# A change to a kernel

A Trainium2 kernel in raw Bass. Each change is traced through the code before it is run; then its result is given, and at the end why.

## The inputs

From the reference program:

~~~python
D_MODEL = 1024
BATCH = 1
SEQ = 512
DEPTH = 2
N_MIXERS = 2
N_SSD_LAYERS = (DEPTH + 1) // 2
N_ATTN_LAYERS = DEPTH // 2
SSD_EXPAND = 2
SSD_D_INNER = SSD_EXPAND * D_MODEL
SSD_HEADDIM = 64
SSD_HEADS = SSD_D_INNER // SSD_HEADDIM
SSD_D_STATE = 128
SSD_GROUPS = 8
SSD_HPG = SSD_HEADS // SSD_GROUPS
SSD_CONV = 5
SSD_CHUNK = 128
SSD_GN = SSD_GROUPS * SSD_D_STATE
SSD_CONV_DIM = SSD_D_INNER + 2 * SSD_GN
SSD_IN_DIM = SSD_D_INNER + SSD_CONV_DIM + 2 * SSD_HEADS
ATTN_HEADS = 8
ATTN_HEAD_DIM = 64
ATTN_V_HEAD = 2 * ATTN_HEAD_DIM
ATTN_QK_DIM = ATTN_HEADS * 2 * ATTN_HEAD_DIM
ATTN_V_DIM = ATTN_HEADS * ATTN_V_HEAD
ATTN_IN_DIM = 2 * ATTN_QK_DIM + 2 * ATTN_V_DIM
Q_BLOCK = 128
REL_BUCKETS = 32
REL_MAX_DIST = 128
RMS_EPS = 1e-6
kernel_name = "bidir_hybrid_ssd_diffattn_trunk"
_drawn_inputs = setup_inputs
def setup_inputs(seed: int = 0) -> dict:
    key = jax.random.key(seed)
    ks = jax.random.split(key, 20)
    f32 = jnp.float32
    nrm = lambda k, shape, scale: jax.random.normal(k, shape, f32) * scale
    NS, NA = N_SSD_LAYERS, N_ATTN_LAYERS
    x = jax.random.normal(ks[0], (BATCH, SEQ, D_MODEL), f32)
    norm_w = 1.0 + nrm(ks[1], (DEPTH, D_MODEL), 0.1)
    ssd_w_in = nrm(ks[2], (NS, D_MODEL, SSD_IN_DIM), D_MODEL ** -0.5)
    ssd_conv_w = nrm(ks[3], (NS, SSD_CONV, SSD_CONV_DIM), SSD_CONV ** -0.5)
    ssd_conv_b = nrm(ks[4], (NS, SSD_CONV_DIM), 0.02)
    dt0 = jnp.exp(jax.random.uniform(ks[5], (NS, 2, SSD_HEADS), f32)
                  * (math.log(0.1) - math.log(0.001)) + math.log(0.001))
    ssd_dt_bias = dt0 + jnp.log(-jnp.expm1(-dt0))
    ssd_a_log = jnp.log(jax.random.uniform(ks[6], (NS, 2, SSD_HEADS), f32, 1.0, 16.0))
    ssd_d = 1.0 + nrm(ks[7], (NS, SSD_HEADS), 0.1)
    ssd_norm_w = 1.0 + nrm(ks[8], (NS, SSD_D_INNER), 0.1)
    ssd_w_out = nrm(ks[9], (NS, SSD_D_INNER, D_MODEL), SSD_D_INNER ** -0.5)
    attn_w_in = nrm(ks[10], (NA, D_MODEL, ATTN_IN_DIM), D_MODEL ** -0.5)
    attn_q_norm = 1.0 + nrm(ks[11], (NA, ATTN_HEAD_DIM), 0.1)
    attn_k_norm = 1.0 + nrm(ks[12], (NA, ATTN_HEAD_DIM), 0.1)
    attn_lambda = nrm(ks[13], (NA, 4, ATTN_HEAD_DIM), 0.1)
    attn_subln = 1.0 + nrm(ks[14], (NA, ATTN_V_HEAD), 0.1)
    attn_w_out = nrm(ks[15], (NA, ATTN_V_DIM, D_MODEL), ATTN_V_DIM ** -0.5)
    rel_bias = nrm(ks[16], (REL_BUCKETS, ATTN_HEADS), 0.5)
    return {"x": x, "norm_w": norm_w,
            "ssd_w_in": ssd_w_in, "ssd_conv_w": ssd_conv_w, "ssd_conv_b": ssd_conv_b,
            "ssd_dt_bias": ssd_dt_bias, "ssd_a_log": ssd_a_log, "ssd_d": ssd_d,
            "ssd_norm_w": ssd_norm_w, "ssd_w_out": ssd_w_out,
            "attn_w_in": attn_w_in, "attn_q_norm": attn_q_norm, "attn_k_norm": attn_k_norm,
            "attn_lambda": attn_lambda, "attn_subln": attn_subln, "attn_w_out": attn_w_out,
            "rel_bias": rel_bias}
def setup_inputs(seed=0):
    import zlib
    import numpy as np
    out = dict(_drawn_inputs(seed))
    spreads = {}
    factors = {'attn_q_norm': 3.129, 'attn_k_norm': 3.475, 'attn_lambda': 8.0}
    for name, (base, spread) in spreads.items():
        noise = np.random.default_rng([zlib.crc32(name.encode()), seed]).standard_normal(out[name].shape)
        drawn = base * np.exp(spread * noise) if base else spread * noise
        out[name] = __import__('jax').numpy.asarray(drawn.astype(out[name].dtype))
    for name, factor in factors.items():
        out[name] = (out[name] * factor).astype(out[name].dtype)
    return out
~~~

## The kernel

This version passes the check below. Parts that the changes do not touch are left out, as marked.

~~~python
import math
from contextlib import ExitStack
from typing import NamedTuple
import numpy as np
import concourse.bass as bass
from concourse import mybir
F32 = mybir.dt.float32
F32R = mybir.dt.float32r
ALU = mybir.AluOpType
ACT = mybir.ActivationFunctionType
AXX = mybir.AxisListType.X
ds = bass.ds
P = 128
L = 512
NC = L // P
D = 1024
KT = D // P
EPS = 1e-6
RING = 4
AHEAD = 3
HEADS, HD, N = 32, 64, 128
GROUPS = 8
HPG = HEADS // GROUPS
GW = HPG * HD
DI = HEADS * HD
COL_X, COL_B, COL_C, COL_DT = DI, 2 * DI, 2 * DI + GROUPS * N, 2 * DI + 2 * GROUPS * N
TAPS = 5
CT = (DI + 2 * GROUPS * N) // P
GT = DI // P
SLOTS = 6
UNITS_SSD = GROUPS * SLOTS
# ... lines 32 to 35 left out
U_O1 = UNITS_SSD
U_AT = U_O1 + UNITS_O1
U_O2 = U_AT + AH * UPH
U_END = U_O2 + 2 * (AH // 2)
O2_UNITS = ((0, 0), (0, 1), (0, 2), (1, 0), (1, 1), (1, 2), (0, 3), (1, 3))
# ... lines 41 to 48 stand in the diff
    per: int
    c: int
# ... lines 51 to 77 left out
def build(nc, x, norm_w, ssd_w_in, ssd_conv_w, ssd_conv_b, ssd_dt_bias, ssd_a_log, ssd_d,
# ... lines 79 to 81 left out
    with stack:
        def sb(name, shape, dt=F32, where=stack):
            return where.enter_context(nc.sbuf_tensor(name, shape, dt))
        def sem(name):
            return stack.enter_context(nc.semaphore(name))
# ... lines 87 to 91 left out
        par = sb("par", [P, PC_END])
        ident = sb("ident", [P, P])
        upto = sb("upto", [P, P])
        from_ = sb("from_", [P, P])
        ones = sb("ones", [P, P])
        expo = sb("expo", [P, 16])
        small = sb("small", [P, 64])
        ssd = ExitStack()
        gT = sb("gT", [P, GT, L], F32, ssd)
        rows = sb("rows", [P, 2 * HPG, L], F32, ssd)
        x_nat = sb("x_nat", [P, NC, GW], F32, ssd)
        x_dec = sb("x_dec", [P, 2, NC - 1, GW], F32, ssd)
        B_nat = sb("B_nat", [P, NC, N], F32, ssd)
        below = sb("below", [P, 2, P], F32, ssd)
        BT = sb("BT", [P, L], F32, ssd)
# ... lines 107 to 119 stand in the diff
        dec2 = sb("dec2", [P, 2, 2, HEADS], F32, ssd)
        bias64 = sb("bias64", [P, 2, 2 * HEADS], F32, ssd)
        ssd.close()
        att = ExitStack()
        oT_hi = sb("oT_hi", [P, AH, L], F32R, att)
# ... lines 125 to 148 left out
        bank = [stack.enter_context(nc.psum_tensor(f"bank{i}", [P, L], F32)) for i in range(8)]
        acs_rows = nc.dram_tensor("acs_rows", (2 * HEADS, L), F32).ap()
        bias_rows = nc.dram_tensor("bias_rows", (AH, 2 * L), F32).ap()
        x_in = [sem(f"x_in{i}") for i in range(NC)]
        par_in, par_in_p, bc_in, dtw_in, rel_in = sem("par_in"), sem("par_in_p"), sem("bc_in"), sem("dtw_in"), sem("rel_in")
        consts, par_fix, par_t, par_done = sem("consts"), sem("par_fix"), sem("par_t"), sem("par_done")
        ss_done, ms_done, rstd_done, hn_nat = sem("ss_done"), sem("ms_done"), sem("rstd_done"), sem("hn_nat")
        hn_t, hn_hi_done, hn_done = sem("hn_t"), sem("hn_hi_done"), sem("hn_done")
        dtw_hi, dtw_lo, dt_mm = sem("dtw_hi"), sem("dtw_lo"), sem("dt_mm")
        dt_sb, dt_t = sem("dt_sb"), sem("dt_t")
        sp_v, sp_a = sem("sp_v"), sem("sp_a")
        acs_mm, acs_sb, acs_t, rows_sb, rows_out = (sem("acs_mm"), sem("acs_sb"), sem("acs_t"),
                                                    sem("rows_sb"), sem("rows_out"))
        bias_f, bias_out = sem("bias_f"), sem("bias_out")
# ... lines 163 to 175 stand in the diff
        h_ss, h_ms, h_rstd, hT_done, hT_hi, hT_lo = (
            sem("h_ss"), sem("h_ms"), sem("h_rstd"), sem("hT_done"), sem("hT_hi"), sem("hT_lo"))
        bias_in = [sem(f"bias_in{i}") for i in range(2)]
        qkvz_in, qk_sqd, qk_ms, qk_rs, qk_ready, tqk_done, qk_hi, qk_lo = (
            sem("qkvz_in"), sem("qk_sqd"), sem("qk_ms"), sem("qk_rs"), sem("qk_ready"), sem("tqk_done"),
            sem("qk_hi"), sem("qk_lo"))
        v_hi_done, v_lo_done, ztan_done, zsub_done, gate_done = (
            sem("v_hi_done"), sem("v_lo_done"), sem("ztan_done"), sem("zsub_done"), sem("gate_done"))
        s_done, smax, e_done, a_done, t_done, at_hi, at_lo, pv_done = (
            sem("s_done"), sem("smax"), sem("e_done"), sem("a_done"), sem("t_done"), sem("at_hi"),
            sem("at_lo"), sem("pv_done"))
        o_copied, o_back = sem("o_copied"), sem("o_back")
        o_in, o_sqd, o_ms, o_rs, og_done, ot_done, ot_hi, ot_lo = (
            sem("o_in"), sem("o_sqd"), sem("o_ms"), sem("o_rs"), sem("og_done"), sem("ot_done"),
# ... lines 190 to 192 left out
        class Own:
# ... lines 194 to 199 left out
            def enter(self, m, per):
                self.first, self.per, self.off = self.n, per, m * per
            def leave(self, trips):
                assert self.n - self.first == self.per, self.n - self.first
                self.n, self.off = self.first + trips * self.per, 0
# ... lines 205 to 213 left out
        stage = x_nat[:, :, :].rearrange("p c w -> p (c w)")
        xs = rows[:, :, :].rearrange("p a b -> p (a b)").rearrange("p (c n) -> p c n", c=NC)
        gT_flat = gT[:, :, :].rearrange("p t n -> p (t n)")
        junk = [gT_flat[:, c * D:(c + 1) * D] for c in range(NC)]
        cw = ssd_conv_w[0].rearrange("k (t c) -> (k t) c", c=P)
# ... lines 219 to 226 stand in the diff
        relb = x_dec[0:AH, 0, 0, 0:BUCKETS]
# ... lines 228 to 233 left out
        def by_block(b):
            return b[:, :].rearrange("p (c n) -> p c n", c=NC)
        def by_dir(t):
            return t[:, :, :, :].rearrange("p c d n -> p c (d n)")
        def pair(k):
            return prev[:, k, :, :].rearrange("p d n -> p (d n)")
        def scan_banks(g):
            if isinstance(g, int) and g == GROUPS - 1:
                return (4, 6, 7), (4, 5, 4, 5)
            return (4, 2, 3), (2, 3, 4, 5)
        def conv_tile(it, slot):
            return (None, None, it * 2, it * 2 + 1, it + GT, it + (GT + GROUPS))[slot]
        oT_hi_flat = oT_hi[:, :, :].rearrange("p t n -> p (t n)")
        oT_lo_flat = oT_lo[:, :, :].rearrange("p t n -> p (t n)")
        def after(eng, s, n):
            if not (isinstance(n, int) and n <= 0):
                eng.wait_ge(s, n)
        def load_rows(queue, g):
# ... lines 252 to 254 left out
            for d in range(2):
                src = acs_rows[ds(g * HPG + d * HEADS, HPG), :]
                queue.dma_start(rows[:, d * HPG:(d + 1) * HPG, :], src.partition_broadcast(P))\
                    .then_inc(rows_in, 16)
# ... lines 259 to 336 left out
        def _(pool):
            own = Own(pool, own_p)
            for dst, src in par_rows[3:]:
                pool.dma_start(dst, src).then_inc(par_in_p, 16)
# ... lines 341 to 343 left out
            nc.gpsimd.memset(from_[:, :], 1.0)
            own(nc.gpsimd.memset(ident[:, :], 0.0))
            nc.gpsimd.affine_select(out=ident[:, :], in_=ident[:, :], compare_op=ALU.not_equal, fill=1.0,
                                    base=0, pattern=[[-1, P]], channel_multiplier=1).then_inc(consts, 1)
            nc.gpsimd.affine_select(out=upto[:, :], in_=upto[:, :], compare_op=ALU.is_ge, fill=0.0,
# ... lines 349 to 355 stand in the diff
            nc.gpsimd.affine_select(out=below[:, 1, :], in_=below[:, 1, :], compare_op=ALU.is_ge, fill=-1.0e30,
                                    base=0, pattern=[[-1, P]], channel_multiplier=1)
            nc.gpsimd.memset(sq_acc[:, :], 0.0).then_inc(consts, 1)
            def power(dst, src, n):
                return nc.gpsimd.tensor_tensor(dst, src, expo[:, 0:n], ALU.pow)
            pool.wait_ge(ms_done, 1)
            power(small[:, 8:12], small[:, 4:8], NC).then_inc(rstd_done, 1)
# ... lines 363 to 377 left out
            def scale_x_dec(g):
                for d in range(2):
                    pool.wait_ge(x_nat_in, g * 3 + 2)
                    after(pool, st_done, g * 3)
                    c0 = d
                    nc.gpsimd.tensor_tensor(
                        x_dec[:, d, :, :].rearrange("p c (r n) -> p c r n", r=HPG),
# ... lines 385 to 407 stand in the diff
                    if slot == 0 and last_g:
                        scale_x_dec(GROUPS - 1)
                    if slot in slots:
# ... lines 411 to 437 stand in the diff
            power(small[:, 36:40], small[:, 32:36], NC).then_inc(h_rstd, 1)
            def head_norm_squares(a):
                pool.wait_ge(qkvz_in, a * NC + NC)
                nc.gpsimd.tensor_tensor(qk_sq[:, :, :], qkvz[:, :, 0:2 * SEG], qkvz[:, :, 0:2 * SEG],
                                        ALU.mult).then_inc(qk_sqd, 1)
# ... lines 443 to 488 left out
        def _(act):
            own = Own(act, own_a)
# ... lines 491 to 514 left out
            for k in range(KT):
                act.wait_ge(hn_t, k + 1)
                nc.scalar.activation(hn_hi[:, k, :], bank[k][:, :], ACT.Copy,
                                     scale=par[:, PC_N0 + k:PC_N0 + k + 1]).then_inc(hn_hi_done, 1)
# ... lines 519 to 522 left out
            nc.scalar.activation(flat(dtb), flat(dtb), ACT.Exp, scale=-1.0).then_inc(sp_a, 1)
            act.wait_ge(sp_v, 2)
            nc.scalar.activation(flat(eacs), flat(xdw), ACT.Ln).then_inc(sp_a, 1)
            def evacuate(m, half, slot):
                u = ssd_unit(m, half, slot)
# ... lines 528 to 550 stand in the diff
                    after(act, yt_done, g * 2)
                    for i in range(2):
                        act.wait_ge(tr_done, g * 4 + i + 1)
                        nc.scalar.copy(x_nat[:, 2 * i:2 * i + 2, :].rearrange("p c w -> p (c w)"),
                                       bank[2 + i][:, :]).then_inc(x_nat_in, 1)
# ... lines 556 to 561 stand in the diff
                    exps(g, r)
            def copy_b(g):
                act.wait_ge(tr_done, g * 4 + 3)
                after(act, st_done, g * 3)
# ... lines 566 to 573 stand in the diff
                        ins = nc.scalar.activation(part, part, ACT.Exp, bias=da[:, c, d, ds(g * HPG + r, 1)])
                ins.then_inc(exp_done, 1)
            def next_hi(k):
                act.wait_ge(hT_done, k + 1)
                nc.scalar.activation(hn_hi[:, k, :], bank[k][:, :], ACT.Copy,
                                     scale=par[:, PC_N1 + k:PC_N1 + k + 1]).then_inc(hT_hi, 1)
            def gated_hi(t):
# ... lines 581 to 590 stand in the diff
                                     scale=par[:, PC_NS + t:PC_NS + t + 1]).then_inc(gs_hi, 1)
            def ssd_iteration(m, half, slots=range(SLOTS), scan=True):
                last_g = isinstance(m, int) and m * 2 + half == GROUPS - 1
                for slot in range(SLOTS):
                    if slot == 1 and last_g:
                        copy_b(GROUPS - 1)
                    if slot in slots:
                        split_hi(ssd_unit(m, half, slot).plus(AHEAD))
                        evacuate(m, half, slot)
                    if scan and slot == 5 and slot in slots:
                        exps(m * 2 + 1 + half, 0)
# ... lines 602 to 611 stand in the diff
                        load_rows(act, m * 2 + 1 + half)
                    if scan and slot == 5 and slot in slots:
                        exps(m * 2 + 1 + half, 1)
            ssd_iteration(-1, 1, range(2, 4), scan=False)
# ... lines 616 to 623 left out
            nc.scalar.copy(tmp[0:2 * HEADS, :], bank[5][0:2 * HEADS, :]).then_inc(rows_sb, 1)
# ... lines 625 to 627 left out
            act.dma_start(bias_rows[:, 0:2 * L - 1], f_rows[:, 0:2 * L - 1]).then_inc(bias_out, 16)
# ... lines 629 to 633 left out
                ssd_iteration(m, 1)
# ... lines 635 to 640 stand in the diff
                if n == 12:
# ... lines 642 to 644 left out
            for i in range(2 * NC):
# ... lines 646 to 649 left out
                nc.scalar.activation(ex[:, 0, :], h[:, c, hf * 512:hf * 512 + 512], ACT.Square,
                                     accum_out=small[:, 20 + i:21 + i]).then_inc(h_ss, 1)
# ... lines 652 to 667 left out
            def stage_ops(m, half, s, has):
# ... lines 669 to 710 left out
                if s == 7 and has(0):
# ... lines 712 to 715 left out
                    for c in range(NC):
                        nc.scalar.activation(qkvz[:, c, :], bank[c][:, :], ACT.Copy,
                                             scale=small[:, 36 + c:37 + c]).then_inc(qkvz_in, 1)
# ... lines 719 to 739 left out
        def _(dve):
            own = Own(dve, own_v)
# ... lines 742 to 766 left out
            V.scalar_tensor_tensor(flat(dtb), flat(dta), -1.0, flat(dta), ALU.mult, ALU.max).then_inc(sp_v, 1)
            dve.wait_ge(sp_a, 2)
            V.tensor_scalar(flat(xdw), flat(dtb), 1.0, None, ALU.add).then_inc(sp_v, 1)
# ... lines 770 to 775 left out
            own(V.scalar_tensor_tensor(flat(dt_), flat(dta), 0.0, flat(eacs), ALU.max, ALU.add))
            V.scalar_tensor_tensor(by_dir(da), by_dir(dt_), -1.0,
                                   bias64[:, 1, :].unsqueeze(1).to_broadcast([P, NC, 2 * HEADS]),
                                   ALU.mult, ALU.mult).then_inc(sp_v, 1)
            V.tensor_scalar(flat(dtb), flat(dt_), 1.0e-37, None, ALU.max).then_inc(sp_v, 1)
# ... lines 781 to 791 stand in the diff
                    else:
                        own(ins)
            def silu(m, half, slot):
                u = ssd_unit(m, half, slot)
# ... lines 796 to 828 stand in the diff
                            prev[:, k, :, :].rearrange("p d (r n) -> p d r n", r=HPG),
                            dec2[:, k, :, ds(g * HPG, HPG)].unsqueeze(3).to_broadcast([P, 2, HPG, HD]),
                            ALU.mult))
                        dve.wait_ge(st_done, g * 3 + k + 2)
# ... lines 833 to 835 left out
                    ins.then_inc(prev_done, 1)
                last_g = isinstance(g, int) and g == GROUPS - 1
                if slot == 3 or slot == 4 and last_g:
                    for c in (range(NC) if not last_g else range(2) if slot == 3 else range(2, NC)):
                        d0, d1 = (1 if c == 0 else 0), (1 if c == NC - 1 else 2)
                        if c == 0:
                            dve.wait_ge(prev_done, g + 1)
                        else:
                            dve.wait_ge(y_done, g * NC + c)
                        dve.wait_ge(off_done, g * NC + c + 1)
                        dve.wait_ge(diag_done, g * 2 + c // 2 + 1)
# ... lines 847 to 853 left out
                        if d1 - d0 == 2:
                            own(ins)
                            ins = V.tensor_tensor(x_nat[:, c, :], x_nat[:, c, :], tmp[:, GW:2 * GW], ALU.add)
                        ins.then_inc(y_done, 1)
                if slot == 5:
# ... lines 859 to 868 stand in the diff
                V.scalar_tensor_tensor(lo, gT[:, t, :], par[:, PC_NS + t:PC_NS + t + 1], f32(hi),
                                       ALU.mult, ALU.subtract).then_inc(gs_done, 1)
            def ssd_iteration(m, half, slots=range(SLOTS), scan=True):
                for slot in range(SLOTS):
                    last_g = isinstance(m, int) and m * 2 + half == GROUPS - 1
                    if slot == 1 and last_g:
                        gated_lo(0)
                        gated_lo(1)
# ... lines 877 to 896 stand in the diff
            dve.wait_ge(acs_mm, 1)
# ... lines 898 to 903 left out
            V.tensor_tensor(flat(xdw), flat(dt_), flat(dta), ALU.mult)
            V.tensor_tensor(flat(da), flat(dtb), flat(acs), ALU.subtract)
            for k in range(2):
                V.tensor_copy(dec2[:, k, 0, :], etot[:, 1 + k, 0, :])
# ... lines 908 to 918 stand in the diff
                ssd_iteration(m, 1)
            own.leave(2)
            ssd_iteration(3, 0)
            ssd_iteration(3, 1, range(2))
# ... lines 923 to 929 stand in the diff
                V.scalar_tensor_tensor(hn_lo[:, k, :], bank[k][:, :], par[:, PC_N1 + k:PC_N1 + k + 1],
                                       f32(hn_hi[:, k, :]), ALU.mult, ALU.subtract).then_inc(hT_lo, 1)
            dve.wait_ge(rstdy, 1)
            dve.wait_ge(xres_in, 16 * NC)
            for hf in range(2):
                dve.wait_ge(unit_done, U_O1 + (hf + 1) * UNITS_O1 // 2)
                for c in range(NC):
                    part = h[:, c, hf * 512:hf * 512 + 512]
                    V.scalar_tensor_tensor(part, bank[4 * hf + c][:, :], small[:, 16 + c:17 + c], part,
                                           ALU.mult, ALU.add).then_inc(h_half, 1)
# ... lines 940 to 1076 left out
        def _(pe):
# ... lines 1078 to 1091 left out
            T.transpose(bank[7][:, P:P + 112], stage[0:112, P:2 * P], ident[0:112, 0:112]).then_inc(par_t, 1)
# ... lines 1093 to 1099 left out
            for k in range(KT):
                pe.wait_ge(hn_done, max(k, 2) + 1)
                w = tuple(t[:, 3, k * 2 * HEADS:(k + 1) * 2 * HEADS] for t in (w_hi, w_lo))
                ins = product(bank[2][0:2 * HEADS, :], w, (hn_hi[:, k, :], hn_lo[:, k, :]), k == 0, k == KT - 1)
            ins.then_inc(dt_mm, 1)
# ... lines 1105 to 1111 stand in the diff
                ins.then_inc(unit_done, 1)
            def scan_ops(g, slot, half):
                last_g = isinstance(g, int) and g == GROUPS - 1
                if slot == 0:
                    pe.wait_ge(silu_done, g * SLOTS + 2)
                    after(pe, y_done, g * NC)
                    for i in range(2):
# ... lines 1119 to 1122 left out
                        ins.then_inc(tr_done, 1)
                if slot == 1:
# ... lines 1125 to 1127 left out
                    pe.wait_ge(silu_done, g * SLOTS + 4)
                    for c in range(NC):
                        ins = T.transpose(bank[4][:, c * P:(c + 1) * P], BT[:, c * P:(c + 1) * P], ident[:, :])
                    ins.then_inc(tr_done, 1)
# ... lines 1132 to 1134 left out
                    ins.then_inc(tr_done, 1)
# ... lines 1136 to 1143 stand in the diff
                            ins = T.matmul(b[:, d * GW:(d + 1) * GW], B_nat[:, c, :], x_dec[:, d, i, :],
                                           start=True, stop=True)
                        ins.then_inc(st_done, 1)
                if slot == 3:
# ... lines 1148 to 1154 stand in the diff
                            ins = T.matmul(bank[6 + c // 2][:, at:at + HD], rows[:, r, c * P:(c + 1) * P],
                                           x_nat[:, c, r * HD:(r + 1) * HD], start=True, stop=True)
                        if c % 2:
                            ins.then_inc(diag_done, 1)
                if slot == 3 or slot == 4 and last_g:
                    pe.wait_ge(prev_done, g + 1)
                    for c in (range(NC) if not last_g else range(2) if slot == 3 else range(2, NC)):
                        if slot == 4:
                            pe.wait_ge(y_done, g * NC + c - 1)
# ... lines 1164 to 1169 left out
                if slot == 5:
                    pe.wait_ge(y_done, g * NC + NC)
                    for j in range(2):
# ... lines 1173 to 1175 left out
                        ins.then_inc(yt_done, 1)
# ... lines 1177 to 1185 left out
            def gated(k, c):
                return col(hn, k, c) if k < KT else col((oT_hi, oT_lo), k - KT, c)
            def out_unit(n):
# ... lines 1189 to 1195 stand in the diff
                out_half(u, 4 * hf, kp, kp == UNITS_O1 // 2 - 1, ready=gs_done if hf == 0 else None)
            def next_t(k):
# ... lines 1198 to 1200 left out
            def ssd_iteration(m, half, slots=range(SLOTS), scan=True):
                beside = isinstance(m, int) and m * 2 + half == GROUPS - 1
# ... lines 1203 to 1214 stand in the diff
                                  ident[0:2 * HEADS, 0:2 * HEADS])
            ins.then_inc(dt_t, 1)
            ssd_iteration(-1, 1, range(2, 4), scan=False)
# ... lines 1218 to 1233 left out
            ssd_iteration(3, 0)
            ssd_iteration(3, 1, range(2))
# ... lines 1236 to 1242 stand in the diff
                    ins.then_inc(ssq_mm, 1)
                if n == 12:
# ... lines 1245 to 1397 left out
~~~

## The check

Each version is built for the chip and then run in the instruction-level simulator with its race detector on. The run must end, and the outputs must be finite and agree with the reference within bounds. A version can fail by a data race, a semaphore race, a deadlock, NaN or inf, wrong values, a read of memory that it has not written, or a refusal by the build. The simulator fills memory that was never written with NaN and refuses most reads of bytes that still belong to an earlier tile.

## Change 1, to the kernel above

~~~diff
--- before.py
+++ after.py
@@ -41,8 +41,8 @@
 LAM_INIT = 0.8 - 0.6 * math.exp(-0.3 * 1)
 BUCKETS, MAX_DIST = 32, 128
 BW = 2 * L - P
-PC_W, PC_B, PC_N0, PC_N1, PC_NS, PC_D = 0, TAPS * CT, TAPS * CT + CT, TAPS * CT + CT + KT, \
-    TAPS * CT + CT + 2 * KT, TAPS * CT + CT + 2 * KT + GT
+PC_W, PC_B, PC_NS, PC_N0, PC_N1, PC_D = 0, TAPS * CT, TAPS * CT + CT, TAPS * CT + CT + GT, \
+    TAPS * CT + CT + GT + KT, TAPS * CT + CT + GT + 2 * KT
 PC_END = PC_D + GT
 class Unit(NamedTuple):
     m: object
@@ -107,13 +107,12 @@
         CTr = sb("CTr", [P, L], F32, ssd)
         xT = sb("xT", [P, 2, 2, L], F32, ssd)
         zT = sb("zT", [P, 2, L], F32, ssd)
-        c_in = sb("c_in", [P, 2, L + TAPS - 1], F32, ssd)
         c_acc = sb("c_acc", [P, 2, L], F32, ssd)
         c_tan = sb("c_tan", [P, L], F32, ssd)
         prev = sb("prev", [P, NC - 1, 2, GW], F32, ssd)
         tmp = sb("tmp", [P, 2 * GW], F32, ssd)
         sq_acc = sb("sq_acc", [P, L], F32, ssd)
-        sq = sb("sq", [P, L], F32, ssd)
+        sq = sb("sq", [P, 2, L], F32, ssd)
         dtw = [sb(n, [P, NC, 2, HEADS], F32, ssd) for n in
                ("dt", "da", "acs", "xdw", "eacs", "etot", "dta", "dtb")]
         dt_, da, acs, xdw, eacs, etot, dta, dtb = dtw
@@ -163,13 +162,12 @@
         raw_in = [sem(f"raw_in{i}") for i in range(RING)]
         hi_done, lo_done, unit_done = sem("hi_done"), sem("lo_done"), sem("unit_done")
         evac, conv_done, tan_done, silu_done = sem("evac"), sem("conv_done"), sem("tan_done"), sem("silu_done")
-        tr_done, x_nat_in, rows_in, mask_f, mask_b, exp_done, m_done = (
-            sem("tr_done"), sem("x_nat_in"), sem("rows_in"), sem("mask_f"), sem("mask_b"), sem("exp_done"),
-            sem("m_done"))
-        xdec_done, st_done, prev_done, diag_done, off_done = (
-            sem("xdec_done"), sem("st_done"), sem("prev_done"), sem("diag_done"), sem("off_done"))
-        y_done, yt_done, yt_used, g_done, sq_done = (
-            sem("y_done"), sem("yt_done"), sem("yt_used"), sem("g_done"), sem("sq_done"))
+        tr_done, x_nat_in, rows_in, mask_done, exp_done, m_done = (
+            sem("tr_done"), sem("x_nat_in"), sem("rows_in"), sem("mask_done"), sem("exp_done"), sem("m_done"))
+        xdec_done, st_done, prev0_in, prev_done, diag_done, off_done = (
+            sem("xdec_done"), sem("st_done"), sem("prev0_in"), sem("prev_done"), sem("diag_done"), sem("off_done"))
+        y_done, yt_done, g_done, sq_in, sq_done = (
+            sem("y_done"), sem("yt_done"), sem("g_done"), sem("sq_in"), sem("sq_done"))
         gs_hi, gs_done, ssq_mm, ssq_sb, rstdy, xres_in, h_half = (
             sem("gs_hi"), sem("gs_done"), sem("ssq_mm"), sem("ssq_sb"), sem("rstdy"), sem("xres_in"), sem("h_half"))
         att_in, att_consts = sem("att_in"), sem("att_consts")
@@ -219,8 +217,8 @@
         par_rows = ((stage[:, 0:P], cw[0:P, :]),
                     (stage[0:32, P:2 * P], cw[P:P + 32, :]),
                     (stage[32:64, P:2 * P], ssd_conv_b.rearrange("a (t c) -> (a t) c", c=P)),
-                    (stage[64:80, P:2 * P], norm_w.rearrange("a (t c) -> (a t) c", c=P)),
-                    (stage[80:96, P:2 * P], ssd_norm_w.rearrange("a (t c) -> (a t) c", c=P)),
+                    (stage[64:80, P:2 * P], ssd_norm_w.rearrange("a (t c) -> (a t) c", c=P)),
+                    (stage[80:96, P:2 * P], norm_w.rearrange("a (t c) -> (a t) c", c=P)),
                     (stage[96:112, 2 * P:2 * P + 2], ssd_d.rearrange("a (t c) -> (a t) c", c=2)))
         o_chan = o_sq[:, :, :].rearrange("p c n -> p (c n)")
         f_rows = prev[0:AH, :, :, :].rearrange("p k d n -> p (k d n)")
@@ -349,7 +347,6 @@
                                     base=0, pattern=[[1, P]], channel_multiplier=-1)
             nc.gpsimd.affine_select(out=from_[:, :], in_=from_[:, :], compare_op=ALU.is_ge, fill=0.0,
                                     base=0, pattern=[[-1, P]], channel_multiplier=1)
-            nc.gpsimd.memset(c_in[:, :, :], 0.0)
             own(nc.gpsimd.memset(below[:, :, :], 0.0))
             nc.gpsimd.affine_select(out=below[:, 0, :], in_=below[:, 0, :], compare_op=ALU.is_ge, fill=-1.0e30,
                                     base=0, pattern=[[1, P]], channel_multiplier=-1)
@@ -385,23 +382,17 @@
                         x_nat[:, c0:c0 + 3, :].rearrange("p c (r n) -> p c r n", r=HPG),
                         xdw[:, c0:c0 + 3, d, ds(g * HPG, HPG)].unsqueeze(3).to_broadcast([P, 3, HPG, HD]),
                         ALU.mult).then_inc(xdec_done, 1)
-            def mask_backward(g):
+            def mask_rows(g, heads):
                 pool.wait_ge(rows_in, g * 32 + 32)
-                for r in range(HPG):
-                    row = rows[:, HPG + r, :].rearrange("p (c n) -> p c n", c=NC)
-                    nc.gpsimd.tensor_tensor(row, row, below[:, 1:2, :].to_broadcast([P, NC, P]), ALU.add)\
-                        .then_inc(mask_b, 1)
+                for r in heads:
+                    pair_ = rows[:, r::HPG, :].rearrange("p d (c n) -> p d c n", c=NC)
+                    nc.gpsimd.tensor_tensor(pair_, pair_, below[:, :, :].unsqueeze(2).to_broadcast([P, 2, NC, P]),
+                                            ALU.add).then_inc(mask_done, 1)
             def squares(g):
                 for j in range(2):
-                    pool.wait_ge(g_done, g * 2 + j + 1)
-                    t = gT_flat[:, ds((g * 2 + j) * L, L)]
-                    own(nc.gpsimd.tensor_tensor(sq[:, :], t, t, ALU.mult))
-                    add = nc.gpsimd.tensor_tensor(sq_acc[:, :], sq_acc[:, :], sq[:, :], ALU.add)
-                    if isinstance(g, int) and g >= GROUPS - 2 and j == 1:
-                        add.then_inc(sq_done, 1)
-                        pool.wait_ge(sq_done, g - (GROUPS - 2) + 1)
-                    else:
-                        own(add)
+                    pool.wait_ge(sq_in, g * 2 + j + 1)
+                    nc.gpsimd.tensor_tensor(sq_acc[:, :], sq_acc[:, :], sq[:, j, :], ALU.add).then_inc(sq_done, 1)
+                    pool.wait_ge(sq_done, g * 2 + j + 1)
             def ssd_iteration(m, half, slots=range(SLOTS), scan=True):
                 last_g = isinstance(m, int) and m * 2 + half == GROUPS - 1
                 for slot in range(SLOTS):
@@ -411,27 +402,24 @@
                         split_lo(ssd_unit(m, half, slot).plus(AHEAD))
                     if scan and slot == 0 and not last_g:
                         if isinstance(m, int) and m * 2 + half == 0:
-                            mask_backward(0)
+                            mask_rows(0, range(HPG))
                         scale_x_dec(m * 2 + half)
-                    if scan and slot == 4 and slot in slots:
-                        mask_backward(m * 2 + 1 + half)
+                    if scan and slot > 3 and slot in slots:
+                        mask_rows(m * 2 + 1 + half, range(2 * slot - 8, 2 * slot - 6))
                     if scan and slot == 2 and not (isinstance(m, int) and m * 2 + half == 0):
                         squares(m * 2 + half - 1)
             ssd_iteration(-1, 1, range(2, 6), scan=False)
             ssd_iteration(0, 0)
             ssd_iteration(0, 1)
             with pool.Fori(1, 3) as m:
-                own.enter(m - 1, 8)
                 ssd_iteration(m, 0)
                 ssd_iteration(m, 1)
-            own.leave(2)
             ssd_iteration(3, 0)
             ssd_iteration(3, 1, range(2))
             for n in range(UNITS_O1):
                 split_lo(fixed(U_O1 + n + AHEAD))
-                if n == 4:
+                if n == 6:
                     squares(GROUPS - 1)
-                if n == 6:
                     pool.wait_ge(ssq_sb, 1)
                     power(small[:, 16:20], small[:, 12:16], NC).then_inc(rstdy, 1)
             pool.wait_ge(h_ms, 1)
@@ -528,23 +516,25 @@
                 it = m * 2 + 1 + half
                 b, p = bank[u.c % 2], u.c % 2
                 act.wait_ge(unit_done, u.u + 1)
+                if slot < 2:
+                    after(act, silu_done, u.u)
+                    nc.scalar.activation(c_tan[:, :], b[:, :], ACT.Tanh, scale=0.5).then_inc(tan_done, 1)
+                    return
                 after(act, silu_done, u.u - 1)
-                if slot < 2:
-                    nc.scalar.mul(c_acc[:, p, :], b[:, :], 0.5).then_inc(evac, 1)
-                    return
                 t = conv_tile(it, slot)
-                nc.scalar.copy(c_in[:, p, TAPS // 2:TAPS // 2 + L], b[:, :])
                 nc.scalar.activation(c_acc[:, p, :], b[:, :], ACT.Identity,
                                      bias=par[:, ds(t + PC_B, 1)],
                                      scale=par[:, ds(t + (PC_W + TAPS // 2 * CT), 1)]).then_inc(evac, 1)
             def tanh(m, half, slot):
                 u = ssd_unit(m, half, slot)
-                if slot < 2:
-                    act.wait_ge(evac, u.u + 1)
-                else:
-                    act.wait_ge(conv_done, (m * 2 + 1 + half) * 4 + (slot - 1))
-                after(act, silu_done, u.u)
-                nc.scalar.activation(c_tan[:, :], c_acc[:, u.c % 2, :], ACT.Tanh).then_inc(tan_done, 1)
+                act.wait_ge(conv_done, (m * 2 + 1 + half) * 4 + (slot - 1))
+                nc.scalar.activation(bank[u.c % 2][:, :], c_acc[:, u.c % 2, :], ACT.Tanh).then_inc(tan_done, 1)
+            def squares(g):
+                for j in range(2):
+                    act.wait_ge(g_done, g * 2 + j + 1)
+                    after(act, sq_done, g * 2 + j - 1)
+                    nc.scalar.activation(sq[:, j, :], gT_flat[:, ds((g * 2 + j) * L, L)], ACT.Square)\
+                        .then_inc(sq_in, 1)
             def scan_ops(g, slot, half):
                 if slot == 0:
                     after(act, y_done, g * NC)
@@ -556,6 +546,10 @@
                 last_g = isinstance(g, int) and g == GROUPS - 1
                 if slot == 1 and not last_g:
                     copy_b(g)
+                if slot == 2:
+                    act.wait_ge(st_done, g * 3 + 1)
+                    after(act, off_done, g * NC)
+                    nc.scalar.copy(pair(0), bank[scan_banks(g)[0][0]][:, :]).then_inc(prev0_in, 1)
                 first = isinstance(g, int) and g == 0
                 for r in ((0,) if first else () if last_g else (2,),
                           (1, 2, 3) if first else (2, 3) if last_g else (3,), (), (), (), ())[slot]:
@@ -566,8 +560,7 @@
                 nc.scalar.copy(B_nat[:, :, :].rearrange("p c w -> p (c w)"), bank[4][:, :])\
                     .then_inc(x_nat_in, 1)
             def exps(g, r):
-                act.wait_ge(mask_f, g * HPG + r + 1)
-                act.wait_ge(mask_b, g * HPG + r + 1)
+                act.wait_ge(mask_done, g * HPG + r + 1)
                 for d in range(2):
                     for c in range(NC):
                         part = rows[:, d * HPG + r, c * P:(c + 1) * P]
@@ -581,10 +574,6 @@
                 if t == 0:
                     act.wait_ge(unit_done, UNITS_SSD)
                 act.wait_ge(g_done, t + 1)
-                if t == KT:
-                    act.wait_ge(sq_done, 1)
-                if t == GT - 2:
-                    act.wait_ge(sq_done, 2)
                 after(act, gs_done, t - KT + 1)
                 dst = hn_hi[:, t, :] if t < KT else oT_hi[:, t - KT, :]
                 nc.scalar.activation(dst, gT[:, t, :], ACT.Copy,
@@ -602,10 +591,10 @@
                     if slot == 1 and last_g:
                         gated_hi(0)
                         gated_hi(1)
-                    if slot in slots and slot < 2:
-                        tanh(m, half, slot)
                     if scan:
                         scan_ops(m * 2 + half, slot, half)
+                    if scan and slot == 1 and not (isinstance(m, int) and m * 2 + half == 0):
+                        squares(m * 2 + half - 1)
                     if slot in slots and slot >= 2:
                         tanh(m, half, slot)
                     if scan and slot == 3 and slot in slots:
@@ -635,6 +624,8 @@
             ssd_iteration(3, 0)
             ssd_iteration(3, 1, range(2))
             for n in range(UNITS_O1):
+                if n == 6:
+                    squares(GROUPS - 1)
                 for t in range(2 * n + 2, min(2 * n + 4, GT)):
                     gated_hi(t)
                 split_hi(fixed(U_O1 + n + AHEAD))
@@ -781,11 +772,13 @@
             def conv(m, half, slot):
                 u = ssd_unit(m, half, slot)
                 t, p = conv_tile(m * 2 + 1 + half, slot), u.c % 2
-                dve.wait_ge(evac, u.u + 1)
+                dve.wait_ge(evac, (m * 2 + 1 + half) * 4 + (slot - 1))
                 taps = [k for k in range(TAPS) if k != TAPS // 2]
                 for k in taps:
-                    ins = V.scalar_tensor_tensor(c_acc[:, p, :], c_in[:, p, k:k + L],
-                                                 par[:, ds(t + (PC_W + k * CT), 1)], c_acc[:, p, :],
+                    sh = k - TAPS // 2
+                    lo, hi = max(0, -sh), L - max(0, sh)
+                    ins = V.scalar_tensor_tensor(c_acc[:, p, lo:hi], bank[p][:, lo + sh:hi + sh],
+                                                 par[:, ds(t + (PC_W + k * CT), 1)], c_acc[:, p, lo:hi],
                                                  ALU.mult, ALU.add)
                     if k == taps[-1]:
                         ins.then_inc(conv_done, 1)
@@ -796,33 +789,25 @@
                 par_ = (1 + half) % 2
                 dst = (zT[:, 0, :], zT[:, 1, :], xT[:, par_, 0, :], xT[:, par_, 1, :], BT[:, :], CTr[:, :])[slot]
                 dve.wait_ge(tan_done, u.u + 1)
-                V.scalar_tensor_tensor(dst, c_tan[:, :], 1.0, c_acc[:, u.c % 2, :], ALU.add, ALU.mult)\
-                    .then_inc(silu_done, 1)
+                tan, arg = (c_tan[:, :], bank[u.c % 2][:, :]) if slot < 2 else \
+                    (bank[u.c % 2][:, :], c_acc[:, u.c % 2, :])
+                V.scalar_tensor_tensor(dst, tan, 1.0, arg, ALU.add, ALU.mult).then_inc(silu_done, 1)
             def heads_of(t, c, g):
                 return t[:, c, :, ds(g * HPG, HPG)]
-            def pair_weights(g, slot):
-                for r in ((0, 1), (2,), (3,))[slot]:
+            def pair_weights(g, heads):
+                for r in heads:
                     dve.wait_ge(exp_done, g * HPG + r + 1)
                     ins = V.tensor_tensor(rows[:, r, :], rows[:, r, :], rows[:, HPG + r, :], ALU.add)
-                    if r:
-                        own(ins)
-                for r in ((), (0, 1, 2), (3,))[slot]:
-                    if r == 0:
-                        dve.wait_ge(tr_done, g * 4 + 4)
+                own(ins)
+                dve.wait_ge(tr_done, g * 4 + 4)
+                for r in heads:
                     V.tensor_tensor(rows[:, r, :], rows[:, r, :], bank[5][:, :], ALU.mult).then_inc(m_done, 1)
-            def mask_forward(g):
-                dve.wait_ge(rows_in, g * 32 + 32)
-                for r in range(HPG):
-                    row = rows[:, r, :].rearrange("p (c n) -> p c n", c=NC)
-                    V.tensor_tensor(row, row, below[:, 0:1, :].to_broadcast([P, NC, P]), ALU.add)\
-                        .then_inc(mask_f, 1)
             def scan_ops(g, slot, half):
                 if slot == 2:
                     after(dve, off_done, g * NC)
                     after(dve, y_done, g * NC)
-                    dve.wait_ge(st_done, g * 3 + 1)
+                    dve.wait_ge(prev0_in, g + 1)
                     state = scan_banks(g)[0]
-                    own(V.tensor_copy(pair(0), bank[state[0]][:, :]))
                     for k in range(2):
                         own(V.tensor_tensor(
                             tmp[:, :].rearrange("p (d r n) -> p d r n", d=2, r=HPG),
@@ -859,10 +844,10 @@
                     for j in range(2):
                         t = gT_flat[:, ds((g * 2 + j) * L, L)]
                         dve.wait_ge(yt_done, g * 2 + j + 1)
-                        V.scalar_tensor_tensor(t, xT[:, half, j, :], par[:, ds(g * 2 + (PC_D + j), 1)],
-                                               bank[6 + j][:, :], ALU.mult, ALU.add).then_inc(yt_used, 1)
-                        dve.wait_ge(yt_used, g * 2 + j + 1)
-                        V.tensor_tensor(t, t, zT[:, j, :], ALU.mult).then_inc(g_done, 1)
+                        own(V.scalar_tensor_tensor(bank[6 + j][:, :], xT[:, half, j, :],
+                                                   par[:, ds(g * 2 + (PC_D + j), 1)], bank[6 + j][:, :],
+                                                   ALU.mult, ALU.add))
+                        V.tensor_tensor(t, bank[6 + j][:, :], zT[:, j, :], ALU.mult).then_inc(g_done, 1)
             def gated_lo(t):
                 dve.wait_ge(gs_hi, t + 1)
                 hi, lo = (hn_hi[:, t, :], hn_lo[:, t, :]) if t < KT else (oT_hi[:, t - KT, :], oT_lo[:, t - KT, :])
@@ -877,20 +862,17 @@
                     if slot >= 2 and last_g:
                         gated_lo(2 * slot - 2)
                         gated_lo(2 * slot - 1)
-                    if scan and slot == 2:
-                        pair_weights(m * 2 + half, slot)
+                    if slot in slots and slot < 2:
+                        silu(m, half, slot)
+                    if scan and slot == 1:
+                        pair_weights(m * 2 + half, (0, 1))
+                        pair_weights(m * 2 + half, (2, 3))
                     if slot in slots and slot >= 2:
                         conv(m, half, slot)
-                    if slot in slots and slot < 2:
-                        silu(m, half, slot)
-                    if scan and slot < 2:
-                        pair_weights(m * 2 + half, slot)
                     if scan and slot < 5:
                         scan_ops(m * 2 + half, slot, half)
                     if slot in slots and slot >= 2:
                         silu(m, half, slot)
-                    if scan and slot == 4 and slot in slots:
-                        mask_forward(m * 2 + 1 + half)
                     if scan and slot == 5:
                         scan_ops(m * 2 + half, slot, half)
             ssd_iteration(-1, 1, range(2, 4), scan=False)
@@ -908,11 +890,10 @@
                 ins = V.tensor_copy(dec2[:, k, 1, :], etot[:, 2 - k, 1, :])
             own(ins)
             ssd_iteration(-1, 1, range(4, 6), scan=False)
-            mask_forward(0)
             dve.wait_ge(bias_out, 16)
             ssd_iteration(0, 0)
             ssd_iteration(0, 1)
-            OWN_V = 2 * (4 * (TAPS - 2) + 3 + 4 + 6)
+            OWN_V = 2 * (4 * (TAPS - 2) + 2 + 3 + 6 + 2)
             with dve.Fori(1, 3) as m:
                 own.enter(m - 1, OWN_V)
                 ssd_iteration(m, 0)
@@ -923,7 +904,7 @@
             for t in range(2 * SLOTS - 2, GT):
                 gated_lo(t)
             dve.wait_ge(ssq_mm, 1)
-            V.tensor_scalar(small[:, 12:16], bank[4][:, 0:NC], 1.0 / DI, EPS, ALU.mult, ALU.add)\
+            V.tensor_scalar(small[:, 12:16], bank[4][:, 0:NC], 0.25 / DI, EPS, ALU.mult, ALU.add)\
                 .then_inc(ssq_sb, 1)
             def next_lo(k):
                 dve.wait_ge(hT_hi, k + 1)
@@ -1105,7 +1086,7 @@
             def project(m, half, slot):
                 u = ssd_unit(m, half, slot)
                 pe.wait_ge(lo_done, u.u + 1)
-                after(pe, evac, u.u - 1)
+                after(pe, silu_done, u.u - 1)
                 for k in range(KT):
                     w = tuple(t[:, u.slot, k * P:(k + 1) * P] for t in (w_hi, w_lo))
                     ins = product(bank[u.c % 2][:, :], w, (hn_hi[:, k, :], hn_lo[:, k, :]), k == 0, k == KT - 1)
@@ -1136,8 +1117,7 @@
                 if slot == 2:
                     pe.wait_ge(xdec_done, g * 2 + 2)
                     pe.wait_ge(x_nat_in, g * 3 + 3)
-                    if last_g:
-                        pe.wait_ge(yt_used, g * 2)
+                    after(pe, g_done, g * 2)
                     for k in range(3):
                         b = bank[scan_banks(g)[0][k]]
                         for d, (c, i) in enumerate(((k, k), (3 - k, 2 - k))):
@@ -1148,7 +1128,6 @@
                     pe.wait_ge(m_done, g * HPG + HPG)
                     if last_g:
                         pe.wait_ge(prev_done, g + 1)
-                    after(pe, yt_used, g * 2)
                     for c in range(NC):
                         for r in range(HPG):
                             at = (c % 2) * GW + r * HD
@@ -1189,7 +1168,8 @@
                 hf, kp = divmod(n, UNITS_O1 // 2)
                 u = fixed(U_O1 + n)
                 if n == 0:
-                    pe.wait_ge(evac, UNITS_SSD)
+                    pe.wait_ge(silu_done, UNITS_SSD)
+                    pe.wait_ge(x_nat_in, (GROUPS - 1) * 3 + 2)
                 pe.wait_ge(lo_done, u.u + 1)
                 if hf == 1 and kp == 0:
                     pe.wait_ge(ssq_sb, 1)
@@ -1203,12 +1183,10 @@
                 for slot in range(SLOTS):
                     if slot in slots:
                         project(m, half, slot)
-                    elif beside and slot > 2:
+                    elif beside:
                         out_unit(slot - 2)
                     if scan:
                         scan_ops(m * 2 + half, slot, half)
-                    if beside and slot == 2:
-                        out_unit(0)
             pe.wait_ge(dt_sb, 1)
             for c in range(NC):
                 ins = T.transpose(bank[3][:, c * 2 * HEADS:(c + 1) * 2 * HEADS], tmp[0:2 * HEADS, c * P:(c + 1) * P],
@@ -1236,7 +1214,7 @@
             for n in range(SLOTS - 2, UNITS_O1):
                 out_unit(n)
                 if n == 6:
-                    pe.wait_ge(sq_done, 2)
+                    pe.wait_ge(sq_done, 2 * GROUPS)
                     for c in range(NC):
                         ins = T.matmul(bank[4][:, c:c + 1], sq_acc[:, c * P:(c + 1) * P], ones[:, 0:1],
                                        start=True, stop=True)
~~~

### Trace

1. Hunks in order.
- `PC_*`: NS moves to columns 192–207, N0 to 208, N1 to 216; D stays at 224.
- `c_in` removed, `sq` doubled.
- Semaphores: `mask_done`, `prev0_in`, `sq_in` added; `mask_f`, `mask_b`, `yt_used` removed.
- `par_rows`: the two norm loads swap.
- Pool: `c_in` memset removed; `mask_rows` masks both directions; `squares` only adds; `own.enter/leave` removed; `squares(7)` at n==6.
- ACT: z tanh from the bank into `c_tan`; conv tanh written into `bank[p]`; new `squares`; `pair(0)` copy; `sq_done` waits leave `gated_hi`.
- DVE: conv reads `bank[p]`; new silu operands; `pair_weights` in slot 1; slot 5 writes `bank[6+j]`; `OWN_V`; `0.25 / DI`.
- PE: waits on `silu_done`, `g_done`, `x_nat_in`, `sq_done` 16; `out_unit(0)` moves before scan slot 2.

2. Parameter layout. The 112 transposed rows give W 128–159, B 160–191, `ssd_norm_w` 192–207, `norm_w` 208–223, D 224–239. This matches the new constants.

3. Scale of z. The old gate was (1+tanh(z/2))·z/2; the new one is (1+tanh(z/2))·z, so `gT` doubles. The sum of squares grows fourfold and `0.25 / DI` restores it. `gT·par[PC_NS]` needs NS halved. The conv path takes Tanh of `c_acc` with no scale, so W and B are halved somewhere. That line is left out, and with it whether its range reaches column 207. The printed constants place NS directly after B and below `PC_N0`.

4. Conv shifts. For k=0: sh=-2, output 2:512, input 0:510; the old read `c_in[t]` = b[t-2] agrees. For k=4: output 0:510, input 2:512. The dropped edge terms were zero padding. `evac` now rises four times per iteration: it=0 waits 1..4, it=1 slot 2 waits 5, it=7 slot 5 waits 32. The counts agree.

5. Operands. The Trainium skill ("PSUM — Partial Sum Buffer") allows VectorE one tensor input from PSUM, and 4-byte writes from ScalarE and VectorE. Conv, both silu forms and both slot 5 instructions each read one bank, and all writes are fp32. Pool touches only `rows`, `below`, `sq`, `sq_acc`. The mask shapes are [P,2,4,128] on both sides.

6. Banks 0/1: can two engines meet? For slot≥2 the chain is PE → `unit_done` → ACT read → `evac` → DVE taps → `conv_done` → ACT write → `tan_done` → DVE read → `silu_done`. PE's `after(pe, silu_done, u.u - 1)` names unit u-2, the previous user of that bank. For slot<2, ACT reads, `tan_done` follows, DVE reads. `c_tan` is rewritten after `silu_done ≥ u.u`. `tan_done` still rises once per unit, in unit order. Every hand-over carries a semaphore.

7. `pair(0)` on ACT. Bank 4 is read after `st_done ≥ 3g+1`. PE rewrites it in slot 3 after `prev_done`, which follows `dve.wait_ge(prev0_in, g + 1)`. Earlier readers of `prev`: PE is covered by `off_done ≥ 4g`, and DVE's multiply of group g-1 precedes `prev_done`, hence those `off_done` counts. `f_rows` aliases `prev` and a DMA reads it until `bias_out`; of the compute engines only DVE waits for that. Does ACT's g=0 copy race with it? ACT's evacuate of unit 5 waits `silu_done ≥ 5`, raised by DVE's silu of unit 4, which comes after `dve.wait_ge(bias_out, 16)`. The copy follows that wait, so the DMA has finished.

8. Banks 6/7. DVE's last read raises `g_done`. PE waits `g_done ≥ 2g` in slot 2, before the g=7 state writes to banks 6/7 (value 14) and before the slot 3 diagonal writes. That replaces both `yt_used` waits.

9. Masks. Slot 4 gives `range(0,2)`, slot 5 `range(2,4)`, so head r of group g makes `mask_done` 4g+r+1, the value `exps` waits for. Group 0 gets 1..4, group 7 ends at 32 in iteration (3,0). Heads 2/3 cover rows 2,6 and 3,7, apart from rows 0,4,1,5 that ACT may be exponentiating.

10. Squares. `sq[:, j]` of group g is rewritten after `sq_done ≥ 2g+j-1`, the add of group g-1 that read it (g=1: 1 and 2; g=7: 13 and 14). Pool waits on its own add each time. The total is 16, PE's wait value. The old 8 pool `own` calls per trip were all in `squares`, so the loop now has none.

11. Removed `sq_done` waits. `oT_hi` is allocated first after `ssd.close()`, and `gT` was first in that scope, so the `oT` writes may overlay `gT`. The readers of `gT` are now ACT's Squares. The same skill page states that the ScalarE queue is strict FIFO. `squares(6)` runs in (3,1) slot 1, before `gated_hi(8)`; `squares(7)` runs at n=6, before `gated_hi(14)`. DVE's `gated_lo(t)` waits `gs_hi ≥ t+1` from the later ACT instruction. Where the remaining attention buffers fall after the 2080-byte shrink is left out.

12. `OWN_V`. The old sum was 12+3+4+6. Now `pair_weights` owns twice, the copy's `own` is gone (4→3), and slot 5 adds 2: 12+2+3+6+2 = 25, as written.

13. `out_unit(0)` writes banks 0–3. Banks 0/1 are free at `silu_done ≥ 48`, banks 2/3 at `x_nat_in ≥ 23`, the second x copy of group 7. Group 7's scan uses banks 4–7 only.

14. Cycles, steady state. PE slot 4 needs silu of slot 2. That needs ACT's tanh after the `pair(0)` copy, which needs PE slot 2. PE slot 5 needs silu of slot 3, after the y steps fed by PE slot 3. The next slot 1 needs silu of slot 5; ACT's `exps(g+1, 0)` before it needs pool's slot 4 mask. DVE slot 1 needs `exp_done` for head 3 and `tr_done ≥ 4g+4`, both produced in slot 1. Every wait points backwards.

15. Cycles, tail. `out_unit(0)` needs `gated_lo(0)` and `gated_lo(1)` and silu of unit 47, all in DVE slot 1 ahead of `pair_weights`. DVE's `gated_lo(2)` needs ACT past the `pair(0)` copy, which needs `st_done ≥ 22`; PE gives it after `out_unit(0)` without DVE slot 2. At n=6 ACT runs `squares(7)`, `gated_hi(14)`, `gated_hi(15)`, then `split_hi`; pool splits, adds and reaches 16; PE raises `ssq_mm`; DVE raises `ssq_sb`. The wait inside `split_hi` is left out; PE's wait for 16 comes after `out_unit(6)`, so units up to 6 can finish first.

16. Weighing. No printed line yields a race, a cycle or an illegal operand. The riskiest new access is ACT's write of `pair(0)` over `f_rows`, closed by `after(act, silu_done, u.u)` behind `dve.wait_ge(bias_out, 16)`. The open points are the halving of NS (wrong values if missing) and the shifted overlay of attention buffers, both in lines left out. The version is expected to pass.

Verdict before the run: it passes the check (chance of passing: 73 in 100).

### Result

The version passed the check. It also gave the right result on a Trainium2 chip.

## Why change 1 passed

A near version produced NaN or inf:

~~~text
NonfiniteError: dt.float32@rows_set+128:[[4096, 128], [1, 128]]_acted has 26 nonfinite elements, 0.15869140625%
~~~

From that version to this one (the hunks that bear on the fault; 8 others are left out):

~~~diff
--- before.py
+++ after.py
@@ -348,4 +348,9 @@
             nc.gpsimd.affine_select(out=from_[:, :], in_=from_[:, :], compare_op=ALU.is_ge, fill=0.0,
                                     base=0, pattern=[[-1, P]], channel_multiplier=1)
+            own(nc.gpsimd.memset(below[:, :, :], 0.0))
+            nc.gpsimd.affine_select(out=below[:, 0, :], in_=below[:, 0, :], compare_op=ALU.is_ge, fill=-1.0e30,
+                                    base=0, pattern=[[1, P]], channel_multiplier=-1)
+            nc.gpsimd.affine_select(out=below[:, 1, :], in_=below[:, 1, :], compare_op=ALU.is_ge, fill=-1.0e30,
+                                    base=0, pattern=[[-1, P]], channel_multiplier=1)
             nc.gpsimd.memset(sq_acc[:, :], 0.0).then_inc(consts, 1)
             def power(dst, src, n):
@@ -378,4 +383,10 @@
                         xdw[:, c0:c0 + 3, d, ds(g * HPG, HPG)].unsqueeze(3).to_broadcast([P, 3, HPG, HD]),
                         ALU.mult).then_inc(xdec_done, 1)
+            def mask_rows(g, heads):
+                pool.wait_ge(rows_in, g * 32 + 32)
+                for r in heads:
+                    pair_ = rows[:, r::HPG, :].rearrange("p d (c n) -> p d c n", c=NC)
+                    nc.gpsimd.tensor_tensor(pair_, pair_, below[:, :, :].unsqueeze(2).to_broadcast([P, 2, NC, P]),
+                                            ALU.add).then_inc(mask_done, 1)
             def squares(g):
                 for j in range(2):
@@ -391,5 +402,9 @@
                         split_lo(ssd_unit(m, half, slot).plus(AHEAD))
                     if scan and slot == 0 and not last_g:
+                        if isinstance(m, int) and m * 2 + half == 0:
+                            mask_rows(0, range(HPG))
                         scale_x_dec(m * 2 + half)
+                    if scan and slot > 3 and slot in slots:
+                        mask_rows(m * 2 + 1 + half, range(2 * slot - 8, 2 * slot - 6))
                     if scan and slot == 2 and not (isinstance(m, int) and m * 2 + half == 0):
                         squares(m * 2 + half - 1)
@@ -546,5 +561,5 @@
                     .then_inc(x_nat_in, 1)
             def exps(g, r):
-                act.wait_ge(rows_in, g * 32 + 32)
+                act.wait_ge(mask_done, g * HPG + r + 1)
                 for d in range(2):
                     for c in range(NC):
@@ -780,20 +795,12 @@
             def heads_of(t, c, g):
                 return t[:, c, :, ds(g * HPG, HPG)]
-            def masked_products(g):
-                dve.wait_ge(tr_done, g * 4 + 4)
-                dve.wait_ge(x_nat_in, g * 3 + 3)
-                V.tensor_tensor(by_block(bank[4]), by_block(bank[5]),
-                                from_[:, :].unsqueeze(1).to_broadcast([P, NC, P]), ALU.mult)
-                own(V.tensor_tensor(by_block(bank[5]), by_block(bank[5]),
-                                    upto[:, :].unsqueeze(1).to_broadcast([P, NC, P]), ALU.mult))
             def pair_weights(g, heads):
                 for r in heads:
                     dve.wait_ge(exp_done, g * HPG + r + 1)
-                    for d in range(2):
-                        row = rows[:, d * HPG + r, :]
-                        ins = V.scalar_tensor_tensor(row, row, BIG, bank[5 - d][:, :], ALU.min, ALU.mult)
+                    ins = V.tensor_tensor(rows[:, r, :], rows[:, r, :], rows[:, HPG + r, :], ALU.add)
                 own(ins)
+                dve.wait_ge(tr_done, g * 4 + 4)
                 for r in heads:
-                    V.tensor_tensor(rows[:, r, :], rows[:, r, :], rows[:, HPG + r, :], ALU.add).then_inc(m_done, 1)
+                    V.tensor_tensor(rows[:, r, :], rows[:, r, :], bank[5][:, :], ALU.mult).then_inc(m_done, 1)
             def scan_ops(g, slot, half):
                 if slot == 2:
~~~

The change moves all masking of `rows` to the pool engine. It holds because the mask still lands before the exponential. `below` carries `fill=-1.0e30` on the unwanted triangle of each direction. `mask_rows` adds it to `rows[:, r::HPG, :]` and raises `mask_done` once per head. `exps` starts with `act.wait_ge(mask_done, g * HPG + r + 1)`: 1..4 for group 0, 32 for head 3 of group 7. Masked entries therefore leave `ACT.Exp` as about zero.

The near version had no `below`. Its `exps` waited only on `rows_in`, and it clamped with `BIG` and `ALU.min` and masked after the exponential. On the unwanted triangle the exponent has the opposite sign, so it likely overflowed. The message names the output of an activation on a block of `rows`: 128 partitions of pitch 4096, 128 elements, offset 128, likely row 0, chunk 1. It counts 26 of 128×128 elements, which is the 0.1587% printed.

The rule comes from the message: the check stops at a nonfinite activation result, before a later clamp runs. Whether that clamp would have repaired the values on a chip is not run.

The trace in hindsight. Step 9 decided it: the `mask_done` counts match the wait in `exps`, though the step never said that the mask prevents overflow in `ACT.Exp`.

Step 11, "The readers of `gT` are now ACT's Squares", is false: `gated_hi` and `gated_lo` read `gT` too. Step 13, "Group 7's scan uses banks 4–7 only", is false: slot 0 uses `bank[2 + i]`, banks 2 and 3, which `x_nat_in` ≥ 23 covers.

Steps 3, 7, 11, 12, 13 and 15 rested on left-out lines (the parameter halving, `ssd_unit`, the attention allocations, `own` calls, `out_half`, `split_hi`). The correct values settle the compensation for the doubled gate, and the pass settles the overlay doubt.

To carry over. When a change moves a triangular mask between engines or across an `ACT.Exp`, check that the additive mask is still applied before the exponential and that the wait in front of it counts that mask for each head. A clamp placed after the exponential comes too late for a check that stops at the first nonfinite result.
